# Differential-attention normalisation moved from the score maps to the attention output (DVE code of `attend` half 1 and of the `mix` piece)

A Trainium2 kernel in raw Bass, reviewed for correctness before it was run.

## The reference

~~~python
import math
import jax, jax.numpy as jnp
from jax import lax
import numpy as np
D_MODEL = 1024
BATCH = 1
SEQ = 512
DEPTH = 1
CHUNK = 64
Q_BLOCK = 128
FOX_HEADS = 8
FOX_HEAD_DIM = 64
FOX_WIDTH = FOX_HEADS * FOX_HEAD_DIM
DIFF_HEADS = 4
DIFF_HALF_DIM = 64
DIFF_HEAD_DIM = 2 * DIFF_HALF_DIM
DIFF_WIDTH = DIFF_HEADS * DIFF_HEAD_DIM
MIX_WIDTH = FOX_WIDTH + DIFF_WIDTH
IN_COLS = 3 * FOX_WIDTH + FOX_HEADS + 3 * DIFF_WIDTH
PEER_HEADS = 8
PEER_N_KEYS = 128
PEER_N_EXPERTS = PEER_N_KEYS * PEER_N_KEYS
PEER_HALF_DIM = 128
PEER_QUERY_DIM = 2 * PEER_HALF_DIM
PEER_TOPK = 16
PEER_TOKEN_BLOCK = 128
RMS_EPS = 1e-6
kernel_name = "hybrid_fox_diffattn_peer_block"
def _rmsnorm(x, g):
    xf = x.astype(jnp.float32)
    y = xf * lax.rsqrt(jnp.mean(xf * xf, axis=-1, keepdims=True) + RMS_EPS)
    return (y * g.astype(jnp.float32)).astype(x.dtype)
def _alibi_slopes(n):
    return jnp.asarray([2.0 ** (-8.0 * (i + 1) / n) for i in range(n)], dtype=jnp.float32)
def _sweep(body, n_blocks):
    out = lax.map(body, jnp.arange(n_blocks))
    nb, b, h, qb, dv = out.shape
    return out.transpose(1, 0, 3, 2, 4).reshape(b, nb * qb, h * dv)
def _forgetting_attention(q, k, v, log_f):
    seq = q.shape[2]
    scale = FOX_HEAD_DIM ** -0.5
    c = jnp.cumsum(log_f, axis=-1)
    key_pos = jnp.arange(seq)
    def body(i):
        start = i * Q_BLOCK
        qb = lax.dynamic_slice_in_dim(q, start, Q_BLOCK, axis=2)
        cq = lax.dynamic_slice_in_dim(c, start, Q_BLOCK, axis=2)
        t = start + jnp.arange(Q_BLOCK)
        logits = (jnp.einsum('bhqd,bhkd->bhqk', qb, k).astype(jnp.float32) * scale
                  + (cq[..., :, None] - c[..., None, :]))
        mask = key_pos[None, :] <= t[:, None]
        p = jax.nn.softmax(jnp.where(mask, logits, -jnp.inf), axis=-1)
        return jnp.einsum('bhqk,bhkd->bhqd', p.astype(v.dtype), v)
    return _sweep(body, seq // Q_BLOCK)
def _differential_attention(q1, k1, q2, k2, v, lam, lambda_init, subln_g):
    seq = q1.shape[2]
    scale = DIFF_HALF_DIM ** -0.5
    slopes = _alibi_slopes(DIFF_HEADS)
    key_pos = jnp.arange(seq)
    def body(i):
        start = i * Q_BLOCK
        q1b = lax.dynamic_slice_in_dim(q1, start, Q_BLOCK, axis=2)
        q2b = lax.dynamic_slice_in_dim(q2, start, Q_BLOCK, axis=2)
        t = start + jnp.arange(Q_BLOCK)
        dist = jnp.abs(t[:, None] - key_pos[None, :]).astype(jnp.float32)
        alibi = -slopes[:, None, None] * dist[None]
        mask = (key_pos[None, :] // CHUNK) <= (t[:, None] // CHUNK)
        l1 = jnp.einsum('bhqd,bhkd->bhqk', q1b, k1).astype(jnp.float32) * scale + alibi
        l2 = jnp.einsum('bhqd,bhkd->bhqk', q2b, k2).astype(jnp.float32) * scale + alibi
        a1 = jax.nn.softmax(jnp.where(mask, l1, -jnp.inf), axis=-1)
        a2 = jax.nn.softmax(jnp.where(mask, l2, -jnp.inf), axis=-1)
        attn = a1 - lam * a2
        o = jnp.einsum('bhqk,bhkd->bhqd', attn.astype(v.dtype), v)
        return _rmsnorm(o, subln_g) * (1.0 - lambda_init)
    return _sweep(body, seq // Q_BLOCK)
def _peer(xn, w_q, sub_keys, u_tab, v_tab):
    b, s, d = xn.shape
    blocks = xn.reshape(-1, PEER_TOKEN_BLOCK, d)
    def body(xb):
        q = (xb @ w_q).reshape(PEER_TOKEN_BLOCK, PEER_HEADS, 2, PEER_HALF_DIM)
        sc = jnp.einsum('thpd,hpkd->thpk', q, sub_keys).astype(jnp.float32)
        s1, i1 = lax.top_k(sc[:, :, 0], PEER_TOPK)
        s2, i2 = lax.top_k(sc[:, :, 1], PEER_TOPK)
        cand = (s1[..., :, None] + s2[..., None, :]).reshape(PEER_TOKEN_BLOCK, PEER_HEADS, -1)
        cidx = (i1[..., :, None] * PEER_N_KEYS + i2[..., None, :]).reshape(PEER_TOKEN_BLOCK, PEER_HEADS, -1)
        top_s, pos = lax.top_k(cand, PEER_TOPK)
        eidx = jnp.take_along_axis(cidx, pos, axis=-1)
        g = jax.nn.softmax(top_s, axis=-1).astype(xb.dtype)
        u_sel = jnp.take(u_tab, eidx, axis=0)
        hid = jax.nn.gelu(jnp.einsum('thkd,td->thk', u_sel, xb), approximate=False) * g
        v_sel = jnp.take(v_tab, eidx, axis=0)
        return jnp.einsum('thk,thkd->td', hid, v_sel)
    return lax.map(body, blocks).reshape(b, s, d)
def setup_inputs(seed: int = 0) -> dict:
    key = jax.random.key(seed)
    ks = jax.random.split(key, 17)
    f32 = jnp.float32
    n = lambda k, shape, sc: jax.random.normal(k, shape, f32) * sc
    return {
        "x": n(ks[0], (BATCH, SEQ, D_MODEL), 1.0),
        "norm1_g": 1.0 + n(ks[1], (DEPTH, D_MODEL), 0.02),
        "w_in": n(ks[2], (DEPTH, D_MODEL, IN_COLS), D_MODEL ** -0.5),
        "b_f": 2.5 + n(ks[3], (DEPTH, FOX_HEADS), 0.5),
        "lambda_q1": n(ks[4], (DEPTH, DIFF_HALF_DIM), 0.1),
        "lambda_k1": n(ks[5], (DEPTH, DIFF_HALF_DIM), 0.1),
        "lambda_q2": n(ks[6], (DEPTH, DIFF_HALF_DIM), 0.1),
        "lambda_k2": n(ks[7], (DEPTH, DIFF_HALF_DIM), 0.1),
        "subln_g": 1.0 + n(ks[8], (DEPTH, DIFF_HEAD_DIM), 0.02),
        "w_out": n(ks[9], (DEPTH, MIX_WIDTH, D_MODEL), MIX_WIDTH ** -0.5),
        "norm2_g": 1.0 + n(ks[10], (DEPTH, D_MODEL), 0.02),
        "peer_w_q": n(ks[11], (DEPTH, D_MODEL, PEER_HEADS * PEER_QUERY_DIM), D_MODEL ** -0.5),
        "peer_sub_keys": n(ks[12], (DEPTH, PEER_HEADS, 2, PEER_N_KEYS, PEER_HALF_DIM), PEER_HALF_DIM ** -0.5),
        "peer_u": n(ks[13], (DEPTH, PEER_N_EXPERTS, D_MODEL), D_MODEL ** -0.5),
        "peer_v": n(ks[14], (DEPTH, PEER_N_EXPERTS, D_MODEL), 0.5),
        "final_g": 1.0 + n(ks[15], (D_MODEL,), 0.02),
    }
def reference(x, norm1_g, w_in, b_f, lambda_q1, lambda_k1, lambda_q2, lambda_k2,
              subln_g, w_out, norm2_g, peer_w_q, peer_sub_keys, peer_u, peer_v, final_g):
    b, s, _ = x.shape
    split_pts = np.cumsum([FOX_WIDTH, FOX_WIDTH, FOX_WIDTH, FOX_HEADS, DIFF_WIDTH, DIFF_WIDTH])
    h = x
    for layer in range(DEPTH):
        xn = _rmsnorm(h, norm1_g[layer])
        proj = xn @ w_in[layer]
        qa, ka, va, fa, qb, kb, vb = jnp.split(proj, split_pts, axis=-1)
        heads_a = lambda t: t.reshape(b, s, FOX_HEADS, FOX_HEAD_DIM).transpose(0, 2, 1, 3)
        log_f = jax.nn.log_sigmoid((fa + b_f[layer]).astype(jnp.float32)).transpose(0, 2, 1)
        out_a = _forgetting_attention(heads_a(qa), heads_a(ka), heads_a(va), log_f)
        heads_b = lambda t: t.reshape(b, s, DIFF_HEADS, DIFF_HEAD_DIM).transpose(0, 2, 1, 3)
        qb_h, kb_h, vb_h = heads_b(qb), heads_b(kb), heads_b(vb)
        lambda_init = 0.8 - 0.6 * math.exp(-0.3 * layer)
        lam = (jnp.exp(jnp.sum(lambda_q1[layer].astype(jnp.float32) * lambda_k1[layer].astype(jnp.float32)))
               - jnp.exp(jnp.sum(lambda_q2[layer].astype(jnp.float32) * lambda_k2[layer].astype(jnp.float32)))
               + lambda_init)
        out_b = _differential_attention(
            qb_h[..., :DIFF_HALF_DIM], kb_h[..., :DIFF_HALF_DIM],
            qb_h[..., DIFF_HALF_DIM:], kb_h[..., DIFF_HALF_DIM:],
            vb_h, lam, lambda_init, subln_g[layer])
        mixed = jnp.concatenate([out_a, out_b], axis=-1)
        h = h + mixed @ w_out[layer]
        hn = _rmsnorm(h, norm2_g[layer])
        h = h + _peer(hn, peer_w_q[layer], peer_sub_keys[layer], peer_u[layer], peer_v[layer])
    return _rmsnorm(h, final_g)
_drawn_inputs = setup_inputs
def setup_inputs(seed=0):
    import zlib
    import numpy as np
    out = dict(_drawn_inputs(seed))
    spreads = {}
    factors = {}
    for name, (base, spread) in spreads.items():
        noise = np.random.default_rng([zlib.crc32(name.encode()), seed]).standard_normal(out[name].shape)
        drawn = base * np.exp(spread * noise) if base else spread * noise
        out[name] = __import__('jax').numpy.asarray(drawn.astype(out[name].dtype))
    for name, factor in factors.items():
        out[name] = (out[name] * factor).astype(out[name].dtype)
    return out
~~~

## The kernel before

This version passed the check below.

Parts that the change does not touch are left out, as marked.

~~~python
import math
from contextlib import ExitStack
import concourse.bass as bass
from concourse import mybir
F32 = mybir.dt.float32
I32 = mybir.dt.int32
U32 = mybir.dt.uint32
ALU = mybir.AluOpType
ACT = mybir.ActivationFunctionType
AX = mybir.AxisListType.X
P = 128
HALF_BANK = 256
BANK = 512
EPS = 1e-6
BIG = 1e30
HUGE = 3e38
LAMBDA_INIT = 0.8 - 0.6 * math.exp(-0.3 * 0)
GROUPS = [[0], [1, 2, 3]]
HOSTS = 1
SHARE_ATTEND = [1.5, 2.2, 3.3, 4.4]
SHARE_ROWS = (3.6, 3.6)
SHARE_COLS = (1.0, 2.2)
EARLY_HEADS = 1
TURN_LAG, VALUES_LAG = 3, 4
COLS = 4
U_RING = 4
V_RING = 4
W_RING = 2
EARLY_PLACES = 6
EARLY_SLABS = 16
S_RING = 6
ROW_RING = 12
FOX = 512
# ... lines 34 to 43 left out
def build(nc, x, g1_cols, slabs, f_cols, b_f, lambda_q1, lambda_k1, lambda_q2, lambda_k2, subln_g,
          norm2_g, sub_cols, peer_u, peer_v, peer_uv, final_g, out):
    _, SEQ, D = x.shape
    KC = D // P
    FH = b_f.shape[1]
    HD = lambda_q1.shape[1]
    DH = subln_g.shape[1]
    NDH = D // 2 // DH
    FW = FH * HD
    TILES = SEQ // P
    K1 = P
    PH = sub_cols.shape[1] // (2 * P)
    TOPK = 16
    SLAB = HALF_BANK
    CHUNK = 64
    slopes = [2.0 ** (-8.0 * (i + 1) / NDH) for i in range(NDH)]
    HEADS = TILES * PH
    max_n = P * max(len(g) for g in GROUPS)
    in_kinds = []
    for kind, base in (("qa", 0), ("ka", FW), ("va", 2 * FW),
                       ("qb", 3 * FW + FH), ("kb", 4 * FW + FH), ("vb", 5 * FW + FH)):
        for c in range(0, FW, SLAB):
            in_kinds.append((kind, base + c, c))
    N_IN, N_OUT = len(in_kinds), (D // BANK) ** 2
    ITEMS = FH + NDH
    MAPS = FH + 2 * NDH
# ... lines 70 to 77 left out
    halves = [(t, half) for g in range(len(GROUPS)) for half in range(2) for t in GROUPS[g]]
    half_no = {th: i for i, th in enumerate(halves)}
    item_list = [(t, it) for t, half in halves for it in items_of(half)]
    item_no = {ti: i for i, ti in enumerate(item_list)}
# ... lines 82 to 97 left out
    def share(p):
# ... lines 99 to 103 left out
        if kind in ("project", "query"):
# ... lines 105 to 107 left out
            return SHARE_ROWS[0] if by_rows else SHARE_COLS[0] + SHARE_COLS[1] * tiles
        return {"norm1": 4, "xT": 2, "forget": 6, "mix": 4, "mixT": 1, "turn": 1, "selq": 2, "norm2": 4, "hT": 2, "lambda": 1, "lamrow": 1, "keys": 1.0 * tiles}[kind]
    def woven(a, b):
        def placed(ps):
# ... lines 112 to 119 left out
    def pieces_of(g):
# ... lines 121 to 128 left out
        for t in tiles:
# ... lines 130 to 133 left out
            for s in range(steps_of(1)):
                dif += [("attend", t, 1, s)]
                if s == 2:
                    dif += [("mixT", g, t - 1, 1)] if t > tiles[0] else [("mixT", g, last, 0)]
            dif += [("mix", g, t)]
        ps += woven(fox, projections(g, N_IN // 2, N_IN))
        if g == 0:
# ... lines 141 to 161 left out
    GRP = TOPK // COLS
    SLOTS = HOSTS * PH * GRP
    GAPS = 2 * COLS + 1
# ... lines 165 to 167 left out
    AFTER = [[] for _ in range(SLOTS * GAPS)]
    total, at = sum(share(p) for p in later), 0.0
    for p in later:
        k = min(SLOTS * GAPS - 1, int(at / total * SLOTS * GAPS))
        searched = p[2] + p[1] * PH if p[0] == "keys" and (p[1] == 0 or p[2] == 0) else None
        assert searched is None or k < (searched - 1) * GRP * GAPS + 2 * COLS, p
        AFTER[k].append(p)
        at += share(p)
    ORDER = BEFORE + [p for ps in AFTER for p in ps]
    MM = []
    slab_order, slab_last_use = [], {}
    for p in ORDER:
        kind, slab_used = p[0], None
        if kind == "mixT":
            MM.append(("mixT", p[2], p[3]))
# ... lines 183 to 196 left out
        if kind == "query" and (len(GROUPS[p[1]]) > 1 or p[2] % 2 == 0):
            slab_used = (p[1], N_IN + N_OUT + p[2] // 2)
        if slab_used is not None:
            if slab_used not in slab_last_use:
                slab_order.append(slab_used)
            slab_last_use[slab_used] = len(MM) - 1
    mm_no = {name: i for i, name in enumerate(MM)}
    xs_no, xs_prev, reader = {}, {}, None
    for p in ORDER:
        if p[0] in ("norm1", "mix", "norm2"):
            kind, t = p[0], p[2]
            xs_no[(kind, t)] = len(xs_no) + 1
            xs_prev[(kind, t)] = reader
            if kind != "mix":
                reader = ("xT" if kind == "norm1" else "hT", t, 1)
    squares = {name: i + 1 for i, name in enumerate(n for n in xs_no if n[0] != "mix")}
    def mm_done(name):
        return mm_no[name] + 1
    ON_SCALAR = ("project", "turn", "mixT", "hT", "query", "keys")
    with ExitStack() as ctx:
        def sb(name, shape, dt=F32):
            return ctx.enter_context(nc.sbuf_tensor(name, shape, dt))
        def sem(name):
            return ctx.enter_context(nc.semaphore(name))
# ... lines 221 to 242 left out
        pT = map_mem[:, S_RING * SEQ:4 * D].rearrange("p (s n) -> p s n", s=2)
        mix = sb("mix", [P, D])
        staged = mix[:, FW:D].rearrange("p (a n) -> p a n", a=2)
        g2b = sb("g2b", [P, D])
        gfb = sb("gfb", [P, D])
# ... lines 248 to 263 left out
        lam_s = sb("lam_s", [1, 8])
        neglam = sb("neglam", [P, 1])
        stat = sb("stat", [P, 16])
        rstd2 = sb("rstd2", [P, TILES])
        negmax = sb("negmax", [P, MAPS])
        rowsum = sb("rowsum", [P, MAPS])
        rinv = sb("rinv", [P, MAPS])
        iota_i = sb("iota_i", [P, 16], I32)
        iota_f = sb("iota_f", [P, 16])
# ... lines 273 to 304 left out
        EARLY_ROWS, FREED_ROWS = 4, 8
        assert len(row_mem) == ROW_RING
        def bank(name):
            return ctx.enter_context(nc.psum_tensor(name, [P, BANK], F32))
# ... lines 309 to 311 left out
        tr_b = bank("tr")
        o_b = bank("o")
        x_in = [sem(f"x_in{t}") for t in range(TILES)]
        consts_in = sem("consts_in")
# ... lines 316 to 335 left out
        pv_done = sem("pv_done")
        o_drained = sem("o_drained")
        topk_step = sem("topk_step")
        gexp_done = sem("gexp_done")
# ... lines 340 to 368 left out
        HOSTED = HOSTS * PH * TOPK
# ... lines 370 to 378 left out
        TK = 28
        TK_IDX = 25
        TK_NEG = 26
        PARTS = 9
        FIN = 3
# ... lines 384 to 386 left out
        def _(sp):
# ... lines 388 to 402 left out
            for n in range(EARLY_PLACES - 1, N_IN):
                load_slab(n)
            sp.dma_start(g2b[:, :], norm2_g.broadcast_to([P, D])).then_inc(gains_in, 16)
            sp.dma_start(subkT[:, :, :].rearrange("p c n -> p (c n)"), sub_cols).then_inc(subk_in, 16)
            for n in range(N_IN, N_IN + N_OUT + 2):
                load_slab(n)
            for t in range(1, TILES):
                sp.dma_start(h[:, t, :], x[0, t * P:(t + 1) * P, :]).then_inc(x_in[t], 16)
            sp.dma_start(gfb[:, :], final_g.rearrange("(a n) -> a n", a=1).broadcast_to([P, D])).then_inc(out_done, 16)
            for n in range(N_IN + N_OUT + 2, len(slab_order)):
                load_slab(n)
# ... lines 414 to 418 left out
        def _(pool):
# ... lines 420 to 428 left out
            def gather_u(n, c):
                if n or c >= U_RING:
                    pool.wait_ge(dot_done, TOPK * n + c + 1 - U_RING)
                nc.gpsimd.indirect_dma_start(
                    out=u_ring[:, c % U_RING, :], out_offset=None, in_=peer_u[0],
                    in_offset=bass.IndirectOffsetOnAxis(ap=eidx[n % 3][:, c:c + 1], axis=0)).then_inc(u_in[c % U_RING], 16)
            def gather_v(n, c):
                if n or c >= V_RING:
                    pool.wait_ge(v_used, TOPK * n + c + 1 - V_RING)
                nc.gpsimd.indirect_dma_start(
                    out=v_ring[:, c % V_RING, :], out_offset=None, in_=peer_v[0],
                    in_offset=bass.IndirectOffsetOnAxis(ap=eidx[n % 3][:, c:c + 1], axis=0)).then_inc(v_in[c % V_RING], 16)
            def gather_row(n, c):
# ... lines 442 to 449 left out
                nc.gpsimd.indirect_dma_start(
                    out=row_mem[place], out_offset=None, in_=peer_uv,
                    in_offset=bass.IndirectOffsetOnAxis(ap=eidx[n % 3][:, c:c + 1], axis=0)).then_inc(row_in[place], 16)
            def numbers_of(n):
# ... lines 454 to 470 left out
        def _(pe):
# ... lines 472 to 502 left out
            def piece(kind, *p):
# ... lines 504 to 532 left out
                elif kind == "mixT":
                    g, t, hf = p
                    if hf == 0:
                        pe.wait_ge(o_drained, half_no[(t, 0)] + 1)
                    else:
                        pe.wait_ge(xs_ready, xs_no[("mix", t)])
                    transposes(("mixT", t, hf), lambda j: mix[:, (4 * hf + j) * P:(4 * hf + j + 1) * P])
                elif kind == "outproj":
                    g, sl, t = p
# ... lines 542 to 574 left out
            def attend(t, half, step):
# ... lines 576 to 600 left out
                if it in items:
# ... lines 602 to 604 left out
                    else:
                        pe.wait_ge(comb_done, NDH * t + it - FH + 1)
                    if k >= 1:
                        pe.wait_ge(tr_drained, k)
# ... lines 609 to 613 left out
                if it in items:
                    k = item_no[(t, it)]
                    pe.wait_ge(tr_drained, k + 1)
                    if it == items[0] and half_no[(t, half)] > 0:
                        pe.wait_ge(o_drained, half_no[(t, half)])
                    w = HD if it < FH else DH
                    col = HD * it if it < FH else DH * (it - FH)
                    vcol = col if it < FH else FW + col
                    for q in range(t + 1):
                        last = nc.tensor.matmul(o_b[:, col:col + w], pT[:, k % 2, q * P:(q + 1) * P], v_all[:, q, vcol:vcol + w],
                                                start=(q == 0), stop=(q == t))
                    last.then_inc(pv_done, 1)
# ... lines 626 to 649 left out
        def _(act):
# ... lines 651 to 655 left out
            def four(b):
                return b[:, :].rearrange("p (c n) -> p c n", c=4)
            def root(dst, src, scale, count=None):
                asked[0] += 1
                given[0] += 1
                act.wait_ge(norm_ask, asked[0])
                nc.scalar.activation(dst, src, ACT.Sqrt, scale=scale, bias=eps[:, 0:1]).then_inc(act_norm, 1)
            def norm_rows(kind, t, st):
                if xs_prev[(kind, t)] is not None:
                    act.wait_ge(mm_full, mm_done(xs_prev[(kind, t)]))
                if xs_no[(kind, t)] > 1:
# ... lines 667 to 674 left out
            def piece(kind, *p):
# ... lines 676 to 678 left out
                elif kind == "norm2":
                    act.wait_ge(*emptied(("outproj", p[0], N_OUT - 1, p[1])))
                    norm_rows(kind, p[1], 4)
                elif kind == "mix":
                    root(stat[:, 12:12 + NDH], stat[:, 8:8 + NDH], 1.0 / DH)
                elif kind == "project":
                    g, sl, q = p
# ... lines 686 to 690 left out
                    elif knd in ("va", "vb"):
                        col += FW if knd == "vb" else 0
                        nc.scalar.activation(v_all[:, GROUPS[g][q], col:col + SLAB], bk[:, 0:SLAB], ACT.Copy).then_inc(mm_copied, 1)
                    else:
# ... lines 695 to 756 left out
                elif kind == "attend":
# ... lines 758 to 761 left out
                    if it in items:
                        for m in maps_of(it):
# ... lines 764 to 766 left out
                            nc.scalar.activation(s, s, ACT.Exp, scale=-1.0, bias=negmax[:, m:m + 1],
                                                 accum_out=rowsum[:, m:m + 1]).then_inc(exp_done, 1)
                    it = items[0] + step - TURN_LAG
                    if it in items:
# ... lines 771 to 791 left out
            act.wait_ge(eps_ready, 1)
            act.wait_ge(pool_const, 6)
            for p_ in BEFORE:
                piece(*p_)
            gate_exp(0)
            for tile in range(HOSTS):
                for n in range(PH * tile, PH * tile + PH):
                    for grp in range(GRP):
                        for gap in range(GAPS):
                            if gap == 2 * COLS - 2:
                                gelu(n, n % 2, grp * COLS)
                            for p_ in pieces_in(n, grp, gap):
                                piece(*p_)
                        if tile and n == PH * tile and grp == 0:
                            fin_rt(tile - 1)
                        if grp == 2:
                            gate_exp(n + 1)
            for n in range(PH * HOSTS, HEADS):
                for grp in range(GRP):
                    peer_group(n, n % 2, grp * COLS)
                    if n % PH == 0 and grp == 0:
                        fin_rt(n // PH - 1)
                    if grp == 2 and n + 1 < HEADS:
                        gate_exp(n + 1)
            fin_rt(TILES - 1)
        @block.vector
        def _(dve):
            chain = [0]
            rooted = [0]
            handed = [0]
            def link(ins):
                chain[0] += 1
                ins.then_inc(dve_chain, 1)
                dve.wait_ge(dve_chain, chain[0])
            def from_act(ins, steps=1):
                ins.then_inc(norm_ask, 1)
                rooted[0] += steps
                dve.wait_ge(act_norm, rooted[0])
            def mm_wait(name):
                dve.wait_ge(mm_full, mm_done(name))
                return mm[mm_no[name] % len(mm)]
            def four(b):
                return b[:, :].rearrange("p (c n) -> p c n", c=4)
            def norm_root():
                rooted[0] += 1
                dve.wait_ge(act_norm, rooted[0])
            def piece(kind, *p):
                if kind == "norm1":
                    g, t = p
                    dve.wait_ge(x_in[t], 16)
                    norm_root()
                    link(nc.vector.reciprocal(stat[:, 2:3], stat[:, 1:2]))
                    nc.vector.tensor_scalar(xs[:, :], h[:, t, :], stat[:, 2:3], None, ALU.mult).then_inc(xs_ready, 1)
                elif kind == "xT":
                    g, t = p
                    j = GROUPS[g].index(t)
                    if j == 0 and g > 0:
                        dve.wait_ge(mm_full, mm_done(("query", g - 1, 2 * PH - 1)))
                    for hf in range(2):
                        bk = mm_wait(("xT", t, hf))
                        nc.vector.tensor_tensor(out=actT[:, 4 * hf:4 * hf + 4, j * P:(j + 1) * P], in0=four(bk),
                                                in1=g1c[:, 4 * hf:4 * hf + 4].unsqueeze(2).broadcast_to([P, 4, P]),
                                                op=ALU.mult).then_inc(mm_drained, 1)
                elif kind == "forget":
                    g, = p
                    n, t0 = P * len(GROUPS[g]), P * GROUPS[g][0]
                    dve.wait_ge(consts_in, 16 * 7)
                    bk = mm_wait(("forget", g))
                    nc.vector.tensor_scalar(z_f[:, 0:n], bk[0:FH, 0:n], bf[:, 0:1], None, ALU.add).then_inc(mm_drained, 1)
                    dve.wait_ge(*emptied(("forget", g)))
                    from_act(nc.vector.scalar_tensor_tensor(out=e_f[:, 0:n], in0=z_f[:, 0:n], scalar=-1.0, in1=z_f[:, 0:n],
                                                            op0=ALU.mult, op1=ALU.max), 2)
                    link(nc.vector.scalar_tensor_tensor(out=z_f[:, 0:n], in0=z_f[:, 0:n], scalar=0.0, in1=e_f[:, 0:n],
                                                        op0=ALU.min, op1=ALU.subtract))
                    init = 0.0 if t0 == 0 else c_all[:, t0 - 1:t0]
                    link(nc.vector.tensor_tensor_scan(c_all[:, t0:t0 + n], ones[0:FH, :].broadcast_to([FH, n]), z_f[:, 0:n],
                                                      init, ALU.mult, ALU.add))
                    for lo in (0, HD):
                        link(nc.vector.tensor_scalar(caug[lo:lo + FH, t0:t0 + n], c_all[:, t0:t0 + n], -1.0, None, ALU.mult))
                elif kind == "selq":
                    g, t = p
                    if t > 0:
                        dve.wait_ge(sc_full, map_no[(t - 1, FH - 1)] + 1)
                    for lo in (0, HD):
                        nc.vector.tensor_tensor(out=selq[lo + 32:lo + 32 + FH, :, :],
                                                in0=c_all[:, t * P:(t + 1) * P].unsqueeze(1).broadcast_to([FH, FH, P]),
                                                in1=ident[0:FH, 0:FH].unsqueeze(2).broadcast_to([FH, FH, P]),
                                                op=ALU.mult).then_inc(selq_ready, 1)
                elif kind == "lambda":
                    link(nc.vector.tensor_tensor(out=lam_in[:, 0:2, :], in0=lam_in[:, 0:2, :], in1=lam_in[:, 2:4, :], op=ALU.mult))
                    from_act(nc.vector.tensor_reduce(lam_s[0:1, 0:2], lam_in[:, 0:2, :], AX, ALU.add))
                    link(nc.vector.tensor_tensor(out=lam_s[0:1, 5:6], in0=lam_s[0:1, 3:4], in1=lam_s[0:1, 2:3], op=ALU.subtract))
                    link(nc.vector.tensor_scalar(sub_c[:, :], sub_c[:, :], 1.0 - LAMBDA_INIT, None, ALU.mult))
                    nc.vector.tensor_scalar(lam_s[0:1, 4:5], lam_s[0:1, 5:6], LAMBDA_INIT, None, ALU.subtract).then_inc(dve_const, 1)
                elif kind == "lamrow":
                    bk = mm_wait(("lamrow",))
                    nc.vector.tensor_copy(neglam[:, :], bk[:, 0:1]).then_inc(mm_drained, 1)
                    dve.wait_ge(*emptied(("lamrow",)))
                elif kind == "attend":
                    attend(*p)
                elif kind == "mix":
                    g, t = p
                    dve.wait_ge(pv_done, item_no[(t, ITEMS - 1)] + 1)
                    if t > 0:
                        dve.wait_ge(mm_full, mm_done(("mixT", t - 1, 1)))
                    nc.vector.tensor_copy(mix[:, FW:D], o_b[:, :]).then_inc(o_drained, 1)
                    dve.wait_ge(o_drained, half_no[(t, 1)] + 1)
                    if xs_prev[("mix", t)] is not None:
                        dve.wait_ge(mm_full, mm_done(xs_prev[("mix", t)]))
                    link(nc.vector.tensor_tensor(out=xs[:, 0:FW], in0=mix[:, FW:D], in1=mix[:, FW:D], op=ALU.mult))
                    from_act(nc.vector.tensor_reduce(stat[:, 8:8 + NDH], xs[:, 0:FW].rearrange("p (a n) -> p a n", a=NDH),
                                                     AX, ALU.add))
                    link(nc.vector.reciprocal(rinv[:, 0:NDH], stat[:, 12:12 + NDH]))
                    mb = mix[:, FW:D].rearrange("p (a n) -> p a n", a=NDH)
                    nc.vector.tensor_tensor(out=mb, in0=mb, in1=rinv[:, 0:NDH].unsqueeze(2).broadcast_to([P, NDH, DH]),
                                            op=ALU.mult).then_inc(xs_ready, 1)
                elif kind == "outproj":
                    g, sl, t = p
                    bk = mm_wait((kind, *p))
                    if sl >= N_OUT // 2:
                        dve.wait_ge(*emptied(("outproj", g, sl - N_OUT // 2, t)))
                    hs = h[:, t, sl % 2 * BANK:(sl % 2 + 1) * BANK]
                    nc.vector.tensor_tensor(out=hs, in0=bk[:, :], in1=hs, op=ALU.add).then_inc(mm_drained, 1)
                elif kind == "norm2":
                    g, t = p
                    dve.wait_ge(*emptied(("outproj", g, N_OUT - 1, t)))
                    norm_root()
                    if t == 0:
                        dve.wait_ge(gains_in, 16)
                    link(nc.vector.reciprocal(rstd2[:, t:t + 1], stat[:, 5:6]))
                    nc.vector.scalar_tensor_tensor(out=xs[:, :], in0=h[:, t, :], scalar=rstd2[:, t:t + 1], in1=g2b[:, :],
                                                   op0=ALU.mult, op1=ALU.mult).then_inc(xs_ready, 1)
            def attend(t, half, step):
                nk = P * (t + 1)
                items = items_of(half)
                it = items[0] + step
                if it in items:
                    for m in maps_of(it):
                        k = map_no[(t, m)]
                        dve.wait_ge(sc_full, k + 1)
                        if k >= S_RING:
                            t0, m0 = map_list[k - S_RING]
                            dve.wait_ge(tr_full, item_no[(t0, item_of(m0))] + 1)
                        strip, scale = (causal, -1.0) if m < FH else (dist, slopes[(m - FH) // 2])
                        nc.vector.tensor_tensor_reduce(out=s_maps[:, k % S_RING, 0:nk], in0=sc_b[k % len(sc_b)][:, 0:nk],
                                                       in1=strip[:, SEQ - nk:SEQ], scale=scale, scalar=HUGE,
                                                       op0=ALU.add, op1=ALU.min, accum_out=negmax[:, m:m + 1]).then_inc(sc_drained, 1)
                it = items[0] + step - 1
                if half == 1 and it in items:
                    m1, m2 = maps_of(it)
                    dve.wait_ge(exp_done, map_no[(t, m2)] + 1)
                    link(nc.vector.reciprocal(rinv[:, m1:m2 + 1], rowsum[:, m1:m2 + 1]))
                    link(nc.vector.tensor_scalar(rinv[:, m2:m2 + 1], rinv[:, m2:m2 + 1], neglam[:, 0:1], None, ALU.mult))
                    s1 = s_maps[:, map_no[(t, m1)] % S_RING, 0:nk]
                    s2 = s_maps[:, map_no[(t, m2)] % S_RING, 0:nk]
                    link(nc.vector.tensor_scalar(s2, s2, rinv[:, m2:m2 + 1], None, ALU.mult))
                    nc.vector.scalar_tensor_tensor(out=s1, in0=s1, scalar=rinv[:, m1:m1 + 1], in1=s2,
                                                   op0=ALU.mult, op1=ALU.add).then_inc(comb_done, 1)
                if half == 0 and step == steps_of(0) - 1:
                    dve.wait_ge(pv_done, item_no[(t, FH - 1)] + 1)
                    link(nc.vector.reciprocal(rinv[:, 0:FH], rowsum[:, 0:FH]))
                    if t > 0:
                        dve.wait_ge(mm_full, mm_done(("mixT", t - 1, 0)))
                    nc.vector.tensor_tensor(out=mix[:, 0:FW].rearrange("p (a n) -> p a n", a=FH),
                                            in0=o_b[:, :].rearrange("p (a n) -> p a n", a=FH),
                                            in1=rinv[:, 0:FH].unsqueeze(2).broadcast_to([P, FH, HD]),
                                            op=ALU.mult).then_inc(o_drained, 1)
            def after_topk(n, k):
                dve.wait_ge(topk_step, TK * n + k)
            def topk_first(n, par):
                dve.wait_ge(*emptied(("keys", n % PH, n // PH)))
                def after(k):
                    after_topk(n, k)
                s1 = [key_sc[:, n, 0:K1], key_sc[:, n, K1:2 * K1]]
                for q in range(2):
                    nc.vector.max(tk_v[:, q, 0:8], s1[q]).then_inc(topk_step, 1)
                for q in range(2):
                    after(q + 1)
                    nc.vector.match_replace(tk_w[:, q, :], tk_v[:, q, 0:8], s1[q], -HUGE).then_inc(topk_step, 1)
                for q in range(2):
                    nc.vector.max_index(tk_i[:, q, 0:8], tk_v[:, q, 0:8], s1[q]).then_inc(topk_step, 1)
                for q in range(2):
                    after(q + 3)
                    nc.vector.max(tk_v[:, q, 8:16], tk_w[:, q, :]).then_inc(topk_step, 1)
                for q in range(2):
                    after(q + 7)
                    nc.vector.max_index(tk_i[:, q, 8:16], tk_v[:, q, 8:16], tk_w[:, q, :]).then_inc(topk_step, 1)
                nc.vector.tensor_tensor(out=cand[:, :, :], in0=tk_v[:, 0, :].unsqueeze(2).broadcast_to([P, TOPK, TOPK]),
                                        in1=tk_v[:, 1, :].unsqueeze(1).broadcast_to([P, TOPK, TOPK]),
                                        op=ALU.add).then_inc(topk_step, 1)
                after(10)
                nc.vector.tensor_copy(tk_if[:, :, :], tk_i[:, :, :]).then_inc(topk_step, 1)
            def topk_second(n, par, part):
                def after(k):
                    after_topk(n, k)
                cf = cand[:, :, :].rearrange("p a b -> p (a b)")
                wf_ = cand_w[:, :, :].rearrange("p a b -> p (a b)")
                if part == 0:
                    after(11)
                    nc.vector.max(top_v[:, 0:8], cf).then_inc(topk_step, 1)
                elif part == 1:
                    after(13)
                    nc.vector.match_replace(wf_, top_v[:, 0:8], cf, -HUGE).then_inc(topk_step, 1)
                    nc.vector.max_index(top_p[:, 0:8], top_v[:, 0:8], cf).then_inc(topk_step, 1)
                elif part == 2:
                    after(14)
                    nc.vector.max(top_v[:, 8:16], wf_).then_inc(topk_step, 1)
                elif part == 3:
                    after(16)
                    nc.vector.max_index(top_p[:, 8:16], top_v[:, 8:16], wf_).then_inc(topk_step, 1)
                elif part == 4:
                    after(17)
                    nc.vector.tensor_scalar(top_hl[:, 0, :], top_p[:, :], 4, None, ALU.logical_shift_right).then_inc(topk_step, 1)
                    nc.vector.tensor_scalar(top_hl[:, 1, :], top_p[:, :], 15, None, ALU.bitwise_and).then_inc(topk_step, 1)
                elif part == 5:
                    after(19)
                    nc.vector.tensor_copy(top_hlf[:, :, :], top_hl[:, :, :]).then_inc(topk_step, 1)
                elif part == 6:
                    after(20)
                    nc.vector.tensor_tensor(out=onehot[:, :, :], in0=top_hlf[:, :, :].rearrange("p a b -> p (a b)").unsqueeze(2).broadcast_to([P, 2 * TOPK, TOPK]),
                                            in1=iota_f[:, :].unsqueeze(1).broadcast_to([P, 2 * TOPK, TOPK]),
                                            op=ALU.is_equal).then_inc(topk_step, 1)
                elif part == 7:
                    for q in range(2):
                        after(21)
                        oh = onehot[:, q * TOPK:(q + 1) * TOPK, :]
                        nc.vector.tensor_tensor(out=oh, in0=oh, in1=tk_if[:, q, :].unsqueeze(1).broadcast_to([P, TOPK, TOPK]),
                                                op=ALU.mult).then_inc(topk_step, 1)
                else:
                    after(23)
                    nc.vector.tensor_reduce(picked[:, :, :].rearrange("p a b -> p (a b)"), onehot[:, :, :], AX, ALU.add).then_inc(topk_step, 1)
                    after(24)
                    if n >= 3:
                        dve.wait_ge(v_used, TOPK * (n - 2))
                    nc.vector.scalar_tensor_tensor(out=eidx[n % 3][:, :], in0=picked[:, 0, :], scalar=float(K1), in1=picked[:, 1, :],
                                                   op0=ALU.mult, op1=ALU.add).then_inc(topk_step, 1)
                    nc.vector.tensor_scalar(gneg[:, :], top_v[:, 0:1], -1.0, None, ALU.mult).then_inc(topk_step, 1)
            def topk_gates(n, par):
                def after(k):
                    after_topk(n, k)
                dve.wait_ge(gexp_done, n + 1)
                nc.vector.reciprocal(gsum[:, :], gsum[:, :]).then_inc(topk_step, 1)
                after(27)
                nc.vector.tensor_scalar(gate[:, par, :], gexp[:, :], gsum[:, 0:1], None, ALU.mult).then_inc(topk_step, 1)
                after(28)
            def dot(n, par, c):
                dve.wait_ge(u_in[c % U_RING], 16 * (TOPK // U_RING) * n + 16 * (c // U_RING + 1))
                nc.vector.tensor_tensor_reduce(out=u_ring[:, c % U_RING, :], in0=u_ring[:, c % U_RING, :], in1=hn[:, :],
                                               scale=1.0, scalar=0.0, op0=ALU.mult, op1=ALU.add,
                                               accum_out=hid[:, par, c:c + 1]).then_inc(dot_done, 1)
            def row_dots(n, par, g0):
                for c in range(g0, g0 + COLS):
                    place, lap = row_place(n, c)
                    dve.wait_ge(row_in[place], 16 * lap)
                    nc.vector.tensor_tensor_reduce(out=u_row(n, c), in0=u_row(n, c), in1=hn[:, :],
                                                   scale=1.0, scalar=0.0, op0=ALU.mult, op1=ALU.add,
                                                   accum_out=hid[:, par, c:c + 1]).then_inc(dot_done, 1)
            def coefs(n, par, g0):
                dve.wait_ge(gelu_done, GRP * n + g0 // COLS + 1)
                nc.vector.tensor_tensor(out=coef[:, par, g0:g0 + COLS], in0=gel[:, par, g0:g0 + COLS],
                                        in1=gate[:, par, g0:g0 + COLS], op=ALU.mult).then_inc(coef_done, 1)
            def add_row(n, par, c):
                dve.wait_ge(v_in[c % V_RING], 16 * (TOPK // V_RING) * n + 16 * (c // V_RING + 1))
# ... lines 1055 to 1058 left out
                nc.vector.scalar_tensor_tensor(out=ht, in0=v_ring[:, c % V_RING, :], scalar=coef[:, par, c:c + 1], in1=ht,
                                               op0=ALU.mult, op1=ALU.add).then_inc(v_used, 1)
            def hn_tile(t):
                ht = h[:, t, :] if isinstance(t, int) else h[:, bass.ds(t, 1), :].rearrange("p a n -> p (a n)")
                rt = rstd2[:, t:t + 1] if isinstance(t, int) else rstd2[:, bass.ds(t, 1)]
                nc.vector.scalar_tensor_tensor(out=hn[:, :], in0=ht, scalar=rt, in1=g2b[:, :], op0=ALU.mult, op1=ALU.mult).then_inc(hn_ready, 1)
                dve.wait_ge(hn_ready, t + 1)
            def fin_tile(t):
# ... lines 1067 to 1075 left out
                nc.vector.tensor_tensor_reduce(out=xs[:, :], in0=fin[:, :], in1=fin[:, :], scale=1.0, scalar=0.0,
                                               op0=ALU.mult, op1=ALU.add, accum_out=stat[:, 6:7]).then_inc(fin_step, 1)
                dve.wait_ge(fin_root, t + 1)
                nc.vector.reciprocal(fin_inv[:, :], stat[:, 7:8]).then_inc(fin_step, 1)
                dve.wait_ge(fin_step, FIN * t + 2)
                nc.vector.scalar_tensor_tensor(out=fin[:, :], in0=fin[:, :], scalar=fin_inv[:, 0:1], in1=gfb[:, :],
                                               op0=ALU.mult, op1=ALU.mult).then_inc(fin_step, 1)
            nc.vector.memset(ones[:, :], 1.0)
            nc.vector.memset(ones_row[:, :], 1.0)
            nc.vector.memset(eps[:, :], EPS).then_inc(eps_ready, 1)
            nc.vector.memset(selq[:, :, :], 0.0)
            link(nc.vector.memset(caug[:, :], 0.0))
            dve.wait_ge(pool_const, 6)
            for lo in (0, HD):
                nc.vector.memset(caug[lo + 32:lo + 40, :], 1.0)
                nc.vector.tensor_copy(selq[lo:lo + FH, :, :], ident[0:FH, 0:FH].unsqueeze(2).broadcast_to([FH, FH, P]))
            nc.vector.tensor_copy(iota_f[:, :], iota_i[:, :])
            link(nc.vector.tensor_copy(dist[:, :], fin[:, 0:SEQ].bitcast(I32)))
            link(nc.vector.scalar_tensor_tensor(out=dist[:, :], in0=dist[:, :], scalar=-1.0, in1=dist[:, :], op0=ALU.mult, op1=ALU.max))
            link(nc.vector.tensor_scalar(dist[0:CHUNK, SEQ - CHUNK:SEQ], dist[0:CHUNK, SEQ - CHUNK:SEQ], BIG, None, ALU.add))
            dve.wait_ge(g1_in, 16)
            for p_ in BEFORE:
# ... lines 1098 to 1113 left out
            for tile in range(HOSTS):
# ... lines 1115 to 1142 left out
                for half in range(2):
                    link(nc.vector.memset(acc[half][:, :], 0.0))
            for n in range(PH * HOSTS, HEADS):
                t, par = n // PH, n % 2
# ... lines 1147 to 1164 left out
_TABLES = ('peer_u', 'peer_v')
_INS = ['x', 'g1_cols', 'slabs', 'f_cols', 'b_f', 'lambda_q1', 'lambda_k1', 'lambda_q2', 'lambda_k2', 'subln_g',
        'norm2_g', 'sub_cols', 'peer_u', 'peer_v', 'peer_uv', 'final_g']
def kernel(**inputs):
# ... lines 1169 to 1181 left out
    for name in _INS:
        a = _np.ascontiguousarray(given[name])
        arrays[f"in_{name}_dram"] = a
        args.append(nc.dram_tensor(f"in_{name}_dram", a.shape, _mybir.dt.from_np(a.dtype), kind="ExternalInput").ap())
    shape = inputs['x'].shape
    args.append(nc.dram_tensor("out_0_dram", shape, _mybir.dt.from_np(_np.dtype('float32')), kind="ExternalOutput").ap())
# ... lines 1188 to 1191 left out
~~~

## The change

The change removes one full-width VectorE pass per differential head. It no longer scales both exponential maps to probabilities before combining them. It combines them unnormalised as e1 + (-lam * r1 / r2) * e2, with the ratio held in one column of `rinv`. The missing factor 1/r1 is applied per head when `mix` drains `o_b` from PSUM, so the plain copy there becomes a broadcast multiply.

~~~diff
--- before.py
+++ after.py
@@ -893,10 +893,13 @@
                     g, t = p
                     dve.wait_ge(pv_done, item_no[(t, ITEMS - 1)] + 1)
                     if t > 0:
                         dve.wait_ge(mm_full, mm_done(("mixT", t - 1, 1)))
-                    nc.vector.tensor_copy(mix[:, FW:D], o_b[:, :]).then_inc(o_drained, 1)
-                    dve.wait_ge(o_drained, half_no[(t, 1)] + 1)
+                    link(nc.vector.reciprocal(rinv[:, FH:MAPS], rowsum[:, FH:MAPS]))
+                    firsts = rinv[:, FH:MAPS].rearrange("p (a b) -> p a b", b=2)[:, :, 0:1]
+                    nc.vector.tensor_tensor(out=mix[:, FW:D].rearrange("p (a n) -> p a n", a=NDH),
+                                            in0=o_b[:, :].rearrange("p (a n) -> p a n", a=NDH),
+                                            in1=firsts.broadcast_to([P, NDH, DH]), op=ALU.mult).then_inc(o_drained, 1)
                     if xs_prev[("mix", t)] is not None:
                         dve.wait_ge(mm_full, mm_done(xs_prev[("mix", t)]))
                     link(nc.vector.tensor_tensor(out=xs[:, 0:FW], in0=mix[:, FW:D], in1=mix[:, FW:D], op=ALU.mult))
                     from_act(nc.vector.tensor_reduce(stat[:, 8:8 + NDH], xs[:, 0:FW].rearrange("p (a n) -> p a n", a=NDH),
@@ -939,14 +942,14 @@
                 it = items[0] + step - 1
                 if half == 1 and it in items:
                     m1, m2 = maps_of(it)
                     dve.wait_ge(exp_done, map_no[(t, m2)] + 1)
-                    link(nc.vector.reciprocal(rinv[:, m1:m2 + 1], rowsum[:, m1:m2 + 1]))
-                    link(nc.vector.tensor_scalar(rinv[:, m2:m2 + 1], rinv[:, m2:m2 + 1], neglam[:, 0:1], None, ALU.mult))
+                    link(nc.vector.reciprocal(rinv[:, m2:m2 + 1], rowsum[:, m2:m2 + 1]))
+                    link(nc.vector.scalar_tensor_tensor(out=rinv[:, m1:m1 + 1], in0=rowsum[:, m1:m1 + 1], scalar=neglam[:, 0:1],
+                                                        in1=rinv[:, m2:m2 + 1], op0=ALU.mult, op1=ALU.mult))
                     s1 = s_maps[:, map_no[(t, m1)] % S_RING, 0:nk]
                     s2 = s_maps[:, map_no[(t, m2)] % S_RING, 0:nk]
-                    link(nc.vector.tensor_scalar(s2, s2, rinv[:, m2:m2 + 1], None, ALU.mult))
-                    nc.vector.scalar_tensor_tensor(out=s1, in0=s1, scalar=rinv[:, m1:m1 + 1], in1=s2,
+                    nc.vector.scalar_tensor_tensor(out=s1, in0=s2, scalar=rinv[:, m1:m1 + 1], in1=s1,
                                                    op0=ALU.mult, op1=ALU.add).then_inc(comb_done, 1)
                 if half == 0 and step == steps_of(0) - 1:
                     dve.wait_ge(pv_done, item_no[(t, FH - 1)] + 1)
                     link(nc.vector.reciprocal(rinv[:, 0:FH], rowsum[:, 0:FH]))
~~~

## The check

The check is the build for the chip, then a run in the instruction-level simulator with its race detector on. The run must end, and the outputs must be finite and agree with the reference within bounds. The ways it can end:

A. it passes
B. a data race: two accesses to the same memory (SBUF, PSUM or DRAM) that nothing orders, a PSUM bank conflict among them
C. a semaphore race: a wait that different increments can meet, or an increment or clear that is not ordered with a wait and can change what the wait sees
D. deadlock or hang: instructions wait on each other for ever, whether the build finds the cycle, the simulator stops, or the run times out
E. NaN or inf turns up in an output or on the way
F. wrong values: finite, but they differ from the reference by more than the check allows
G. a read of memory that was never written or still holds another tile's data, or an access out of bounds
H. the build refuses the kernel: no space, an operand or instruction that the hardware rules do not allow, or a check of the builder such as low-precision accumulation
I. the chip stops the program with an error

## The review, before the run

**Algebra.** The old code formed e1/r1 + neglam·e2/r2. The new code sets `rinv[m2] = 1/r2` and `rinv[m1] = r1·neglam·rinv[m2]`, then `s1 = s2·rinv[m1] + s1`. After PV it multiplies by 1/r1, which gives the same value. The row maximum is already subtracted by the exp bias, so the unnormalised maps are modest in fp32. Safe.

**Shapes.** MAPS is 8 + 2·4 = 16, so `rinv[:, FH:MAPS]` has 8 columns. Splitting with b=2 and taking `0:1` picks columns 8, 10, 12, 14. These are the m1 of each pair, which agrees with `slopes[(m - FH) // 2]`. The broadcast to [P, 4, 128] matches both `o_b` and `mix[:, FW:D]`. One PSUM input and one SBUF input are allowed.

**`rowsum` lifetime.** `mix` reads `rowsum[:, FH:MAPS]` later than before. In group 1 the halves run (1,1), (2,1), (3,1), so the next exps reuse those columns. Each exp works on scores that the DVE reduce drains for that map, and that reduce is issued after `mix(t)`. The `rowsum` read in `mix` is linked before it. Earlier exps were waited for through `exp_done`. Safe.

**`rinv` reuse.** The last combine reads `rinv[m1]` without a link, and `mix` overwrites it. Between them stands `dve.wait_ge(pv_done, item_no[(t, ITEMS - 1)] + 1)`. That follows from `comb_done` through PE's transposes and PV matmuls. Both small ops in `attend` are linked. Later `attend` writes follow the linked ops in `mix`. Safe.

**`s_maps`.** `s2` is now only read. Reuse of a slot waits on `tr_full` of the item that owned it, and that follows `comb_done`. The in-place `out=s1, in1=s1` is elementwise on the same addresses. Safe.

**`o_b` and `o_drained` counts.** There is still one increment per half. `half_no` is (0,0)=0, (0,1)=1, (1,0)=2, (2,0)=3, (3,0)=4, (1,1)=5, (2,1)=6, (3,1)=7. PE's waits still meet the same values. No deadlock, and no second increment source appears.

**`mix[:, FW:D]`: the least trusted place.** The writer is the new `tensor_tensor(... in0=o_b ..., in1=firsts ...)` with `.then_inc(o_drained, 1)`. The next DVE instruction is `link(nc.vector.tensor_tensor(out=xs[:, 0:FW], in0=mix[:, FW:D], in1=mix[:, FW:D], ...))`. It reads all 512 columns just written.

The old code had `dve.wait_ge(o_drained, half_no[(t, 1)] + 1)` between the two, waiting for 2, 6, 7 and 8 on the four tiles. The change deletes that line together with the copy. The new `link` wraps the reciprocal before the write, so it says nothing about the write's completion. The `link` on the squares waits only after the read has been issued.

The only remaining wait is `dve.wait_ge(mm_full, mm_done(xs_prev[("mix", t)]))`. That names an earlier `xT` or `hT` transpose on PE. It frees `xs` and does not depend on this tile's drain, so it cannot cover the write.

Program order on one engine is not enough. The Trainium skill's VectorE page says a DVE instruction's pipeline drain does not make a same-engine read-after-write safe, and it measured stale tail columns. The kernel follows the same rule throughout: `link`, `after(k)`, `dve.wait_ge(hn_ready, t + 1)` after `hn_tile`, and the wait on `emptied(("lamrow",))` after `neglam`. An unordered write and read of the same SBUF bytes is what a race detector reports. It would fire at the first `mix`, tile 0.

The later in-place `mb` multiply comes after the linked squares and `from_act`, so it is ordered. If the detector ignored same-engine pairs, the simulated values would be correct and the kernel would pass.

Chances: A 7, B 87, C 1, D 1, E 0.5, F 1.5, G 0.5, H 1, I 0.5.

Forecast: B

## The result

The version failed with a data race.

~~~text
RaceCondition: Single-core race (core 0)
READ(mix) without proper synchronization with prior op WRITE(mix) which is DVE instruction #80, but this READ is only synchronized with DVE instructions through #79.
Prior Instruction I-7977 : DVE TensorTensor wait:S[dve_chain]>=22 out=[dt.float32@mix_set+512:[[1024, 128], [1, 512]]] in=[dt.float32@o_set:[[512, 128], [1, 512]], dt.float32@rinv_set+8:[[16, 128], [2, 4], [0, 128]]] op=AluOpType.mult  update:S[o_drained]++1
Current Instruction I-7979 : DVE TensorTensor wait:S[mm_full]>=2 out=[dt.float32@xs_set:[[1024, 128], [1, 512]]] in=[dt.float32@mix_set+512:[[1024, 128], [1, 512]], dt.float32@mix_set+512:[[1024, 128], [1, 512]]] op=AluOpType.mult  update:S[dve_chain]++1
~~~

## The repair

A later version passed the same check. Against the failing version:

~~~diff
--- before.py
+++ after.py
@@ -893,18 +893,19 @@
                     g, t = p
                     dve.wait_ge(pv_done, item_no[(t, ITEMS - 1)] + 1)
                     if t > 0:
                         dve.wait_ge(mm_full, mm_done(("mixT", t - 1, 1)))
                     link(nc.vector.reciprocal(rinv[:, FH:MAPS], rowsum[:, FH:MAPS]))
                     firsts = rinv[:, FH:MAPS].rearrange("p (a b) -> p a b", b=2)[:, :, 0:1]
                     nc.vector.tensor_tensor(out=mix[:, FW:D].rearrange("p (a n) -> p a n", a=NDH),
                                             in0=o_b[:, :].rearrange("p (a n) -> p a n", a=NDH),
                                             in1=firsts.broadcast_to([P, NDH, DH]), op=ALU.mult).then_inc(o_drained, 1)
+                    dve.wait_ge(o_drained, half_no[(t, 1)] + 1)
                     if xs_prev[("mix", t)] is not None:
                         dve.wait_ge(mm_full, mm_done(xs_prev[("mix", t)]))
                     link(nc.vector.tensor_tensor(out=xs[:, 0:FW], in0=mix[:, FW:D], in1=mix[:, FW:D], op=ALU.mult))
                     from_act(nc.vector.tensor_reduce(stat[:, 8:8 + NDH], xs[:, 0:FW].rearrange("p (a n) -> p a n", a=NDH),
                                                      AX, ALU.add))
                     link(nc.vector.reciprocal(rinv[:, 0:NDH], stat[:, 12:12 + NDH]))
                     mb = mix[:, FW:D].rearrange("p (a n) -> p a n", a=NDH)
                     nc.vector.tensor_tensor(out=mb, in0=mb, in1=rinv[:, 0:NDH].unsqueeze(2).broadcast_to([P, NDH, DH]),
                                             op=ALU.mult).then_inc(xs_ready, 1)
~~~

## Why

The fault is in the `mix` piece on VectorE. The edit replaced two lines and put back the function of only one of them. The removed lines were:

`nc.vector.tensor_copy(mix[:, FW:D], o_b[:, :]).then_inc(o_drained, 1)`
`dve.wait_ge(o_drained, half_no[(t, 1)] + 1)`

The copy became a broadcast multiply that still ends in `.then_inc(o_drained, 1)`. The wait was dropped. What follows is the conditional wait on `mm_full`, then the squares `link(nc.vector.tensor_tensor(out=xs[:, 0:FW], in0=mix[:, FW:D], in1=mix[:, FW:D], op=ALU.mult))`. These read every column the multiply has just written.

The tool's message maps onto these lines:

- The prior instruction writes `mix_set+512`, 512 columns. It reads `o_set`, and `rinv_set+8` with pattern `[2, 4], [0, 128]`, which is `firsts`. It waits for `S[dve_chain]>=22` and updates `S[o_drained]`. This is the new multiply, and its wait is the one left by the `link` around the reciprocal before it.
- The current instruction reads `mix_set+512` twice, writes `xs_set`, waits for `S[mm_full]>=2` and updates `S[dve_chain]`. This is the squares.

The multiply is DVE instruction #80. The read is "only synchronized with DVE instructions through #79". The last VectorE completion the engine had waited for came before the multiply, and that fits the linked reciprocal.

Two waits stand near the read, and neither covers the write. `S[mm_full]>=2` concerns TensorE filling a bank and protects `xs` from being overwritten too early. The `link` on the squares waits only after the squares have been issued. The increment of `o_drained` existed, but VectorE no longer waited on it before the squares.

The repair adds one line, `dve.wait_ge(o_drained, half_no[(t, 1)] + 1)`, straight after the multiply. It is the line that had been deleted.

It orders the pair properly, as the counts show. `halves` runs (0,0), (0,1), (1,0), (2,0), (3,0), (1,1), (2,1), (3,1), so `half_no[(t, 1)]` is 1, 5, 6, 7 and the waits are for 2, 6, 7 and 8. In the code printed there are two increment sites. One is the drain at the end of half 0 in `attend`, and the other is this multiply. Each raises the semaphore by one per half. If the halves are drained in the order of `halves`, the value needed for tile t is reached only when that tile's multiply has completed. The wait is therefore a real dependency and does not merely silence the detector.

The rest of the change stayed in the passing version untouched: the unnormalised combine, the ratio in `rinv[:, m1:m1 + 1]`, the later reciprocal of `rowsum`, and the `firsts` broadcast. None of it caused the failure. The pass also covers the numerics and the longer lifetimes of `rowsum` and `rinv` in this check.

The evidence does not show what values the failing version would have produced, because the detector stopped it. Wrapping the multiply in `link` is not an alternative that any run tried, and the instruction already carries the `o_drained` increment.

## On a chip

The Trainium skill's VectorE page says that back-to-back VectorE instructions without a semaphore are not safe for a read after a write, and reports measured stale reads of a `[P,1]` scalar and of a tile's tail columns. Here the squares stream the same 512 columns from the start, in the order they were written, so whether any column would really be stale is not shown (not run). If one were, the mean square would be wrong, and with it the head's normalisation, with no error raised.

## The review in hindsight

The review was right in letter, place and mechanism. The deciding step was to compare the removed pair of lines with their replacement and see that the increment survived while the wait did not: "The change deletes that line together with the copy."

It then closed both apparent substitutes. The `link` on the reciprocal comes before the write, and the `mm_full` wait concerns `xs`. The tool's waits, `S[dve_chain]>=22` on the write and `S[mm_full]>=2` on the read, are these two.

Nothing in its list of safe items was contradicted, since the repair left those lines alone and the version passed this check.

One limit is worth adding. The review cited the measured stale tail columns, whereas this reader starts at the first column, not the tail. That measurement supports the rule that a semaphore is needed, but does not show that this particular read would be stale on a chip.

## What to carry to other kernels

When an instruction that both produces data and signals a semaphore is replaced, list the waits that followed the old one and check that each still follows the new one, including waits by the same engine on its own semaphore. Two VectorE instructions in program order are not thereby ordered for a read after a write. A wait for the completion of the instruction before the producer does not cover the producer, and neither does a wait on another engine's progress that does not itself depend on the producer.
